# A change to a kernel

A Trainium2 kernel in raw Bass. Each change is traced through the code before it is run; then its result is given, and at the end why.

## The inputs

From the reference program:

~~~python
D_MODEL = 1024
BATCH = 1
SEQ = 512
DEPTH = 2
N_MIXERS = 2
HEAD_DIM = 64
A_Q_HEADS = 12
A_KV_HEADS = 4
A_GROUP = A_Q_HEADS // A_KV_HEADS
WINDOW = 128
BLOCK = 128
SPAN = BLOCK + 2 * WINDOW
B_HEADS = 12
GRID_W = 64
NB_ROWS_MAX = 8
NB_COLS = 16
MEM_HEADS = 4
MEM_LEN = 256
N_BUCKETS = 32
MAX_DISTANCE = 128
D_FF = -(-8 * D_MODEL // (3 * 256)) * 256
RMS_EPS = 1e-6
A_IN = (A_Q_HEADS + 2 * A_KV_HEADS + MEM_HEADS) * HEAD_DIM
B_IN = (3 * B_HEADS + MEM_HEADS) * HEAD_DIM
MIX_WIDTH = (A_Q_HEADS + MEM_HEADS) * HEAD_DIM
NEG = -1e30
DEPTH_2 = 1
CHUNK = 64
RWKV_HEAD_DIM = 64
RWKV_WIDTH = D_MODEL
RWKV_HEADS = RWKV_WIDTH // RWKV_HEAD_DIM
CONV_WIDTH = D_MODEL
CONV_KERNEL = 31
DECAY_LORA = D_MODEL // 16
A_LORA = D_MODEL // 16
V_LORA = D_MODEL // 32
G_LORA = D_MODEL // 8
D_FF_2 = -(-8 * D_MODEL // (3 * 256)) * 256
N_IN_COLS = 3 * RWKV_WIDTH + 2 * CONV_WIDTH + 2 * D_MODEL
LN_EPS = 1e-5
GN_EPS = 64e-5
_drawn_inputs = setup_inputs
def setup_inputs(seed=0):
    out = dict(first_inputs(seed))
    for name, value in second_inputs(seed + 1).items():
        if name != "x":
            out[name + "_2"] = value
    return out
def setup_inputs(seed=0):
    import zlib
    import numpy as np
    out = dict(_drawn_inputs(seed))
    spreads = {}
    factors = {'sink_a': 8.0,
     'post_ffn_norm_2': 3.04,
     'decay_w1_2': 3.373,
     'decay_w2_2': 3.676,
     'gn_w_2': 4.063,
     'gn_b_2': 48.262,
     'conv_b_2': 8.0,
     'conv_ln_b_2': 36.916,
     'conv_ln_w_2': 5.798}
    for name, (base, spread) in spreads.items():
        noise = np.random.default_rng([zlib.crc32(name.encode()), seed]).standard_normal(out[name].shape)
        drawn = base * np.exp(spread * noise) if base else spread * noise
        out[name] = __import__('jax').numpy.asarray(drawn.astype(out[name].dtype))
    for name, factor in factors.items():
        out[name] = (out[name] * factor).astype(out[name].dtype)
    return out
~~~

## The kernel

This version passes the check below. Parts that the changes do not touch are left out, as marked.

~~~python
import numpy as np
import concourse.bass as bass
from concourse import mybir
from contextlib import ExitStack
P = 128
D = 1024
KD = D // P
TOK = 512
NT = TOK // P
HD = 64
HEADS = 12
MEM = 256
# ... lines 13 to 15 left out
RH = D // HD
C = 64
# ... lines 18 to 21 left out
SPAN_A = 384
# ... lines 23 to 28 stand in the diff
        "norm_ffn_pre", "norm_ffn_pre", "norm_ffn_post", "norm_ffn_post",
# ... lines 30 to 38 left out
M_STRICT, M_INCL, M_LOW, M_EYE, M_CENTER, M_BLOCKS, N_MASKS = 0, 1, 2, 4, 5, 7, 8
BS, NB = 16, 4
# ... lines 41 to 43 left out
    half = np.arange(P) // HD
# ... lines 45 to 47 left out
    half, exact = 16, 8
# ... lines 49 to 89 left out
    def __init__(self, src, kc, scale=None, split=False, by_side=False):
        self.src, self.kc, self.scale, self.split, self.by_side = src, kc, scale, split, by_side
# ... lines 92 to 95 left out
def build(nc, t, out, scratch):
# ... lines 97 to 100 left out
    with ctx:
# ... lines 102 to 105 left out
        sg = Signals()
        base = 16512
        cursor = [base]
        def at(name, shape, offset, dt=f32):
            return nc.alloc_sbuf_tensor_at(name, shape, dt, offset=offset)
        def take(name, shape, dt=f32):
# ... lines 112 to 121 left out
        ones_col = take("ones_col", [P, 8])
        eps = take("eps", [P, 8])
        tok_stat = take("tok_stat", [P, 2, 8])
# ... lines 125 to 134 left out
        wa2 = at("wa2", [P, D], o)
        lora_wa = at("lora_wa", [P, TOK], o + 4096)
        lora_g = at("lora_g", [P, TOK], o + 6144)
        cursor[0] = o + 8192
        x_off = cursor[0]
# ... lines 140 to 188 left out
        u_r, u_kk = u_rkk[:, 0, :, :], u_rkk[:, 1, :, :]
        v_first, u_w, u_k, u_b = (at(f"u_{n}", [P, KD, TOK], big + (i + 2) * unit) for i, n in enumerate(("v0", "w", "k", "b")))
        c_hi = at("c_hi", [P, KD, TOK], big + 3 * unit, f32r)
        c_lo = at("c_lo", [P, KD, TOK], big + 2 * unit, f32r)
        u_cum = at("u_cum", [P, KD, TOK], h_off)
# ... lines 194 to 199 left out
        wk = {}
        for n, shape, o in (("mrbk", [P, 2, 2, RH, C], h_off), ("lak", [P, RH, C], big + 2 * unit),
                            ("tri", [P, RH, C], big + 2 * unit + 4096), ("z", [P, 2, 8, C], big + 2 * unit + 8192),
# ... lines 203 to 212 stand in the diff
        y_rstd = at("y_rstd", [P, 64], big + 98304 + 512)
        pick = [at("pick0", [P, 8, HD], big + 98304 + 768, f32r), at("pick1", [P, 8, HD], o_mem + 4096, f32r)]
        rows_hi = at("rows_hi", [P, TOK], x_off + 26624, f32r)
        rows_lo = at("rows_lo", [P, TOK], spread_off, f32r)
        tmp = [at(f"tmp{i}", [P, NC, C + 1], x_off + 2112 * i) for i in range(10)]
# ... lines 218 to 223 stand in the diff
        end = max(ro, ffo + 8192, so + 12288 + 3072 + 2048, big + 98304 + 768 + 2048)
        assert end <= nc.sbuf_usable_end, (end, nc.sbuf_usable_end)
        ps = ctx.enter_context(nc.psum_tensor("ps", [P, 8, 512], f32))
# ... lines 227 to 237 left out
        def cols(w, c0):
# ... lines 239 to 283 left out
        RKV_ORDER = (1, 0, 2)
# ... lines 285 to 295 left out
        for which in RKV_ORDER:
# ... lines 297 to 302 left out
        L = {}
# ... lines 304 to 319 left out
        used, hi_done, lo_done = sg["panel_used"], sg["w_hi_ready"], sg["w_lo_ready"]
# ... lines 321 to 373 left out
        def turned_parts(u, i):
            rows = [m for _, m, _ in u["v"]]
# ... lines 376 to 392 left out
        def wide(p):
            return p < lora.p0 - 6 or p >= L["out2"].p0 + 2
        def oldest_first(slots_of):
            taken, slots = {}, []
            for p in range(len(panels)):
                for i in slots_of(p):
                    taken.setdefault(i, p - 0.5 if p >= 8 else i - 8)
                slot = min(slots_of(p), key=lambda i: taken[i])
# ... lines 401 to 407 stand in the diff
            return same[-1] if same else None
        raw_before = [before(raw_slot, p) for p in range(len(panels))]
# ... lines 410 to 414 left out
        def freed(eng, g):
            eng.wait_ge(bank_free[g % 4], g // 4 + 1)
        LEVELS = (4, 5)
        def place(h):
            return 8 * (h >> 3) + 2 * (h & 3) + (h >> 2 & 1)
        def lab_column(c):
            return 4 * (c >> 1 & 1) + 2 * (c >> 2) + (c & 1)
# ... lines 422 to 428 left out
        products = []
        for j in range(NC // 2):
            first, last = inverse(j, LEVELS[0]), inverse(j, LEVELS[1])
# ... lines 432 to 436 left out
            else:
# ... lines 438 to 443 left out
                products += [("bT", j), ("lv", j), ("kT", j)]
        x0, u0, ys0, x1, u1, ys1 = [(k, i) for i in (NC - 2, NC - 1) for k in ("x", "u", "ys")]
        products += [x0, ("bonus", 0), u0, ("sums", 2), ys0,
# ... lines 447 to 454 stand in the diff
            return (0, 1)
        done_at, out_at, before_at = {}, {}, []
        total, outs = 0, [0] * 8
        for m, product in enumerate(products):
# ... lines 459 to 464 left out
        bank_out = [sg[f"bank_out{i}"] for i in range(8)]
        def bank_clear(eng, bank):
            eng.wait_ge(bank_out[bank], outs[bank])
        def side(block):
            return slice(64 * block, 64 * block + 64)
        def written(eng, product, part=0):
            eng.wait_ge(sg["product_done"], done_at[product, part])
        def half_out(eng, kind, i, part=0):
            m = product_at[(kind, i)]
            if part in parts_of((kind, i)):
                eng.wait_ge(bank_out[2 * slot_of(m) + part], out_at[(kind, i), part])
# ... lines 476 to 487 stand in the diff
                ins = eng.tensor_tensor(below, below, step, ALU.add)
                if k < BS - 2:
                    link(ins)
            return ins
        def spread_blocks(eng, j):
            shape = [P, RH, NB, BS]
            return eng.tensor_tensor(wk["tri"][:, :, :].rearrange("p h (q n) -> p h q n", n=BS),
                                     wk["inv"][:, j, :, :].unsqueeze(2).broadcast_to(shape),
                                     masks[:, M_BLOCKS, 0:NB].unsqueeze(1).unsqueeze(3).broadcast_to(shape), ALU.mult)
        vec_loads = []
        i = 0
        while i < len(VECS):
            name = VECS[i]
            cnt = VECS.count(name)
            if name == "r_k_2":
                rows = t[name][0].rearrange("(c e) n -> c (e n)", e=2)
            else:
                a = t[name] if len(t[name].shape) == 2 else t[name][0]
                rows = a.rearrange("v (c p) -> (v c) p", p=P)
# ... lines 507 to 525 left out
        def cols_of(half):
            return slice(HALF * half, HALF * half + HALF)
# ... lines 528 to 555 left out
        r0 = L["rwkv_out"].g0
        GATE_BANKS = [(r0 + 2 + i) % 4 for i in range(2)]
        Y_SPREAD_BANKS = (4, 5)
# ... lines 559 to 566 stand in the diff
        def scale_by_decay(dve, c):
            d, inv = ps[:, decay_bank(c), :], ps[:, decay_bank(c) + 1, :]
            by_chunk = d.rearrange("p (n t) -> p n t", t=C)
            kk = u_kk[:, c, :].rearrange("p (n t) -> p n t", t=C)
            dve.wait_ge(sg["decay"], 3 * (c + 1))
            nc.vector.tensor_tensor(u_r[:, c, :], u_r[:, c, :], d, ALU.mult)
            dve.wait_ge(sg["b_ready"], c + 1)
            nc.vector.tensor_tensor(kk[:, :, 1:C], kk[:, :, 1:C], by_chunk[:, :, 0:C - 1], ALU.mult)
            nc.vector.scalar_tensor_tensor(u_b[:, c, :], u_b[:, c, :], -1.0, inv, ALU.mult, ALU.mult).then_inc(sg["b_tilde"], 1)
            nc.vector.tensor_tensor(u_k[:, c, :], u_k[:, c, :], inv, ALU.mult).then_inc(sg["k_tilde"], 1)
        @block.sync
        def _(sp):
# ... lines 579 to 581 left out
            for p, pan in enumerate(panels):
# ... lines 583 to 588 left out
                if p == 4:
# ... lines 590 to 592 left out
                    sp.dma_start(sinks[:, :], bass.AP(t["sink_a"].tensor, t["sink_a"].offset, [[0, P], [1, HEADS]])
                                 ).then_inc(sg["sink_loaded"], 16)
                if p == L["z"].p0 + 4:
# ... lines 596 to 603 stand in the diff
                    written(sp, ("z", (NC // 2 - 1, LEVELS[1], 1)))
                if p == L["rwkv_out"].p0 + 6:
                    for par in range(2):
                        sp.wait_ge(sg[f"z_out{par}"], 16 * 3 * KD // 2)
                    product_out(sp, "pairs", (NC // 2 - 1, 1, 1))
                    product_out(sp, "bT", NC // 2 - 1)
                    for c in range(KD):
                        sp.dma_start(u_b[:, c, :], scratch["conv"][c]).then_inc(sg[f"merge_in{c // 2}"], 16)
# ... lines 612 to 679 left out
        def _(pool):
# ... lines 681 to 779 left out
            def b_of(c):
                pool.wait_ge(sg["rk_ready"], c + 1)
                nc.gpsimd.tensor_tensor(u_b[:, c, :], u_b[:, c, :], u_kk[:, c, :], ALU.mult).then_inc(sg["b_ready"], 1)
            for i in range(3 * KD):
# ... lines 784 to 787 left out
                        b_of(c)
# ... lines 789 to 794 stand in the diff
            pool.wait_ge(sg["k_tilde"], KD)
            pool.dma_start(g2[:, :], t["g_2_2"][0]).then_inc(sg["g2_loaded"], 16)
            pool_own = [0]
            def link(ins):
                pool_own[0] += 1
                ins.then_inc(sg["pool_own"], 1)
                pool.wait_ge(sg["pool_own"], pool_own[0])
            for j in range(NC // 2):
# ... lines 803 to 805 left out
                for e in range(2):
                    w = wk["lab"][:, j, 8 * e:8 * e + 8, :]
                    nc.gpsimd.tensor_tensor(w, w, masks[:, M_EYE:M_EYE + 1, :].broadcast_to([P, 8, C]), ALU.add
                                            ).then_inc(sg["lab_eye"], 1)
# ... lines 810 to 816 stand in the diff
            for c in range(KD):
# ... lines 818 to 822 left out
            for c in range(1, KD):
                pool.wait_ge(sg["y_scaled"], c + 1)
                nc.gpsimd.tensor_tensor(u_r[:, c, :], u_r[:, c, :], u_v[:, c, :], ALU.add).then_inc(sg["y_bonus"], 1)
# ... lines 826 to 842 left out
        def _(act):
# ... lines 844 to 846 left out
            def link(ins):
                own[0] += 1
                ins.then_inc(sg["act_own"], 1)
                act.wait_ge(sg["act_own"], own[0])
# ... lines 851 to 890 left out
            def copy_out(name, dst, scale=1.0):
                for i, b in groups(name):
                    nc.scalar.activation(dst(i), ps[:, b, 0:dst(i).free_size()], ACT.Copy,
                                         scale=scale).then_inc(bank_free[b], 1)
# ... lines 895 to 897 left out
            def squares(src, dst, ready, count, width=TOK):
                for c in range(KD):
# ... lines 900 to 914 stand in the diff
                    act.wait_ge(sg["t_ready"], n["t"] + c + 1)
                    nc.scalar.activation(h_hi[:, c, 0:width], src[:, c, 0:width], ACT.Copy,
                                         scale=(gain(c) if gain else 1.0)).then_inc(hh, 1)
                n["t"] += KD
            n["t"] = 0
            def prenorm_late(version, x_count, gain, name, permuted=False):
                act.wait_ge(used, last_reader[version - 1])
# ... lines 922 to 1179 left out
            for i, b in groups("rkv"):
                which, c = RKV_ORDER[i // KD], i % KD
                nc.scalar.activation((u_r, u_k, v_first)[which][:, c, :], ps[:, b, :], ACT.Copy,
                                     scale=omu[:, which, c:c + 1]).then_inc(sg["rkv_own_part"], 1)
# ... lines 1184 to 1202 left out
            def kk_norm_of(p):
                act.wait_ge(sg["kk_sums"], p + 1)
                if p >= 2:
                    act.wait_ge(sg["kk_rec"], p - 1)
# ... lines 1207 to 1219 stand in the diff
                bank = decay_bank(c)
                nc.scalar.activation(ps[:, bank, :], u_cum[:, c, :], ACT.Exp, scale=-DECAY).then_inc(sg["decay"], 1)
                nc.scalar.activation(ps[:, bank + 1, :], u_cum[:, c, :], ACT.Exp, scale=DECAY).then_inc(sg["decay"], 1)
                nc.scalar.activation(decay_end[:, c, :], cum[:, :, C - 1], ACT.Exp, scale=-DECAY).then_inc(sg["decay"], 1)
            def staged(i, b):
                if i >= 2:
                    act.wait_ge(sg[f"z_out{i % 2}"], 16 * (i // 2))
                nc.scalar.activation(z_t[i % 2], ps[:, b, :], ACT.Copy).then_inc(bank_free[b], 1)
            def beside(i):
                if i == 2:
# ... lines 1230 to 1243 stand in the diff
                        conv_high(c - 1)
                if i == max(SILU_SLOTS):
                    conv_high(KD - 1)
                if 0 <= i - KS < NP:
                    kk_of(2 * (i - KS))
# ... lines 1249 to 1257 stand in the diff
                    decay_of(c)
            act.wait_ge(sg["x_out"], 16)
            for i, b in groups("z"):
                staged(i, b)
                beside(i)
            n["t"] += KD
# ... lines 1264 to 1275 stand in the diff
                    src = ps[:, bank, :].rearrange("p (h n) -> p h n", n=C)
                    if kind == "ys" and part == 0:
                        written(act, product)
                        nc.scalar.activation(u_k[:, :, i * C:(i + 1) * C], src, ACT.Square).then_inc(sg["y_sq"], 1)
                        nc.scalar.activation(u_r[:, :, i * C:(i + 1) * C], src, ACT.Copy).then_inc(bank_out[bank], 1)
# ... lines 1281 to 1295 left out
                    if kind == "v":
                        written(act, product, part)
                        for cb in range(2):
                            ins = nc.scalar.activation(wk["uv"][side(1 - cb), i % 2, cb, part::2, :], src[side(1 - cb)], ACT.Copy)
# ... lines 1300 to 1326 left out
            for c in range(KD):
                act.wait_ge(sg["t_ready"], n["t"] + c + 1)
                nc.scalar.activation(h_hi[:, c, :], u_r[:, c, :], ACT.Copy).then_inc(hh, 1)
# ... lines 1330 to 1332 left out
            for c in range(KD):
# ... lines 1334 to 1340 stand in the diff
            for c, b in groups("rwkv_out"):
                act.wait_ge(sg["t_ready"], n["t"] + c + 1)
                nc.scalar.activation(m_hi[:, c, :], u_kk[:, c, :], ACT.Copy).then_inc(hh, 1)
# ... lines 1344 to 1351 left out
        def _(dve):
            n = {"rms": 0, "spread": 0, "hid": 0, "step": 0, "post": 0, "gate": 0, "pre": 0, "scaled": 0}
            own = [0]
            def link(ins):
                own[0] += 1
                ins.then_inc(sg["dve_own"], 1)
                dve.wait_ge(sg["dve_own"], own[0])
# ... lines 1359 to 1732 left out
            for i in range(3 * KD):
                which, c = RKV_ORDER[i // KD], i % KD
# ... lines 1735 to 1741 left out
            def add_up(src, ready):
                acc = ps[:, 6, :]
                for c in range(1, KD):
                    ready(c)
                    a = src[:, 0, :] if c == 1 else acc
                    o = u_w[:, 0, :] if c == KD - 1 else acc
                    ins = nc.vector.tensor_tensor(o, src[:, c, :], a, ALU.add)
# ... lines 1749 to 1762 stand in the diff
                                        ).then_inc(sg["conv_scaled"], 1)
# ... lines 1764 to 1770 left out
            def kk_and_k(c):
                dve.wait_ge(sg["kk_spread"], c + 1)
                nc.vector.scalar_tensor_tensor(u_kk[:, c, :], u_kk[:, c, :], -1.0, ps[:, 5 + c % 2, :], ALU.mult, ALU.mult
                                               ).then_inc(sg["kk_ready"], 1)
# ... lines 1775 to 1777 left out
                link(nc.vector.tensor_tensor(u_k[:, c, :], u_k[:, c, :], a, ALU.mult))
                if c >= 2:
# ... lines 1780 to 1785 stand in the diff
                nc.vector.tensor_tensor(c_lo[:, c, :], u_kk[:, c, :], c_hi[:, c, :].bitcast(f32), ALU.subtract
                                        ).then_inc(hl, 1)
            dve.wait_ge(sg["x_out"], 16)
            for i in range(KS + 1, KS + 8):
                p = i - KS - 3
                if 0 <= p < NP:
                    kk_and_k(2 * p)
# ... lines 1793 to 1816 stand in the diff
                m = masks[:, i:i + 1, :]
                return (m if len(shape) == 3 else m.unsqueeze(1)).broadcast_to(shape)
            def mask4(i, parts):
                m = masks[parts, i:i + 1, :].unsqueeze(1)
# ... lines 1821 to 1827 stand in the diff
                        product_out(dve, "lab", j)
                    if batch:
                        dve.wait_ge(sg["lab_eye"], 8)
                        link(nc.vector.tensor_scalar(by_row, block, chosen, None, ALU.mult))
                        return
                added = by_row if q else masks[:, M_BLOCKS, BS:2 * BS].unsqueeze(1).broadcast_to([P, 2 * RH, BS])
                ins = nc.vector.scalar_tensor_tensor(by_row, block, chosen, added, ALU.mult, ALU.add)
                if q == NB - 1:
                    ins.then_inc(sg["blocks_read"], 1)
                    dve.wait_ge(sg["blocks_read"], batch + 1)
# ... lines 1838 to 1844 stand in the diff
                    gather(1, 0)
                    gather(1, 1)
                if product == ("x", 0):
                    gather(1, 2)
                if product == ("z", (1, LEVELS[0], 0)):
                    gather(1, 3)
                if product == ("z", (1, LEVELS[0], 1)):
                    turn_blocks(1)
                if product == ("ys", 1):
                    dve.wait_ge(sg["blocks_inverted"], 1)
                    blocks_back(1)
# ... lines 1856 to 1884 stand in the diff
                        by_head = ps[:, bank:bank + 2, :].rearrange("p e (c n) -> p e c n", n=2 * C)
                        dst = wk["mrbk"][:, j % 2, cb, 8 * half:8 * half + 8, :].rearrange("p (c e) n -> p e c n", e=2)
                        nc.vector.tensor_tensor(dst, by_head[:, :, :, 0:C], mask4(M_INCL, slice(0, P)), ALU.mult)
                        dst = wk["lak"][side(1 - cb), 8 * half:8 * half + 8, :].rearrange("p (c e) n -> p e c n", e=2)
                        nc.vector.tensor_tensor(dst, by_head[side(1 - cb), :, :, C:2 * C], mask4(M_STRICT, side(1 - cb)), ALU.mult
                                                ).then_inc(bank_out[bank], 1)
# ... lines 1891 to 1975 left out
            for half in range(2):
                spread()
                part = cols_of(half)
                for c in range(KD + 1):
# ... lines 1980 to 1984 left out
                    if c % 2 == 1:
                        dve.wait_ge(sg["post_scaled"], base + KD * half + c)
                        x = x_res[:, c - 1, part]
                        nc.vector.tensor_tensor(x, x, h_out[:, c - 1, part], ALU.add).then_inc(sg["x_new_dve"], 1)
# ... lines 1989 to 1994 left out
# ... lines 1995 to 2003 stand in the diff
                    ins.then_inc(sg["sums_done"], 1)
# ... lines 2005 to 2012 left out
            reader = []
# ... lines 2014 to 2073 left out
            def project(name, width=TOK, between=None, within=None, gates_read=None, begun=False):
                l = L[name]
                if name in PAIRED and not begun:
                    pair_start(name)
                    for k in range(KD):
                        pair_chunk(name, k)
                if gates_read:
                    pe.wait_ge(*gates_read)
                for i in range(2 if name in PAIRED else 0, l.groups - 2 if name in IN_HALVES else l.groups):
                    g = l.g0 + i
                    if g >= 4:
                        freed(pe, g - 4)
                    for q in range(l.per_group):
                        p = l.p0 + i * l.per_group + q
                        pan = panels[p]
                        if p in in_halves:
                            pe.wait_ge(sg["w_hi_half"], in_halves[p])
                            pe.wait_ge(sg["w_lo_half"], in_halves[p])
                        else:
                            pe.wait_ge(hi_done, p + 1)
                            if p in low_in_halves:
                                pe.wait_ge(sg["first_low"], low_in_halves[p])
                            else:
                                pe.wait_ge(lo_done, p + 1)
                        for k in range(pan.kc):
                            if within and k == 4 and i in within:
                                within[i]()
                            if p in in_halves and k == 4:
                                pe.wait_ge(hi_done, p + 1)
                                pe.wait_ge(lo_done, p + 1)
                            if p in low_in_halves and k == 4:
                                pe.wait_ge(lo_done, p + 1)
                            last = three(g, p, k, operand(name, l, k, i, q), slice(0, width), q == 0 and k == 0,
                                         q == l.per_group - 1 and k == pan.kc - 1)
                        last.then_inc(used, 1)
                    if between and i in between:
                        between[i]()
# ... lines 2111 to 2193 left out
            def all_freed(name):
                for g in range(L[name].g1 - 4, L[name].g1):
                    freed(pe, g)
# ... lines 2197 to 2358 left out
            project("lora", between={2: pre_sums}, within={3: lambda: token_spread("t_ready", n["t"])})
            project("conv_in")
# ... lines 2361 to 2384 stand in the diff
                    for j in range(NT):
# ... lines 2386 to 2410 left out
            def beside(i):
# ... lines 2412 to 2418 stand in the diff
                if 0 <= p < NP:
                    rk_sums(2 * p)
                if 0 <= i - KS - 1 < NP:
                    kk_sums(i - KS - 1)
                if 0 <= i - KS - 2 < NP:
                    kk_spread(2 * (i - KS - 2))
# ... lines 2425 to 2467 stand in the diff
                        for e in range(2):
                            dst, at_c = ps[:, banks[e], c % 4 * 2 * C:(c % 4 + 1) * 2 * C], tokens(j, cb)
# ... lines 2470 to 2472 left out
                    last.then_inc(sg["product_done"], 1)
# ... lines 2474 to 2540 left out
                                last = nc.tensor.matmul(ps[side(second), banks[cb], k * C:(k + 1) * C], wk["lab"][side(cb), j, place(h), :],
                                                        wk["tri"][side(cb), place(h), :], start=True, stop=True)
# ... lines 2543 to 2680 left out
def kernel(**inputs):
# ... lines 2682 to 2694 left out
    padded[16:-16] = rpb
# ... lines 2696 to 2702 stand in the diff
    build(nc, t, out, scratch)
    r = run_bass_kernel_spmd(nc, [arrays], core_ids=[0])
    return r.results[0]["out"]
~~~

## The check

Each version is built for the chip and then run in the instruction-level simulator with its race detector on. The run must end, and the outputs must be finite and agree with the reference within bounds. A version can fail by a data race, a semaphore race, a deadlock, NaN or inf, wrong values, a read of memory that it has not written, or a refusal by the build. The simulator fills memory that was never written with NaN and refuses most reads of bytes that still belong to an earlier tile.

## Change 1, to the kernel above

~~~diff
--- before.py
+++ after.py
@@ -23,6 +23,8 @@
 PT_BUFFERS = 6
 SCORE_BUFFERS = 6
 TURN_LAG = 4
+CUM_STAGES = 4
+CUM_SLOTS = (3, 4, 5, 6)
 SPAN_B = 256
 GRID_R, GRID_C = 8, 64
 VECS = ["norm_mem", "norm_mem", "norm_mix_pre", "norm_mix_pre", "norm_mix_post", "norm_mix_post",
@@ -203,10 +205,11 @@
                             ("xx", [P, 2, 8, C], big + 2 * unit + 12288), ("lab", [P, 4, RH, C], raw_off),
                             ("bk", [P, 2, RH, C], x_off), ("triT", [P, 2, 8, C], x_off + 8192),
                             ("triT_last", [P, 2, 8, C], x_off + 12288), ("inv", [P, 4, RH, BS], x_off + 16384),
-                            ("rows", [P, BS, 2, BS], x_off + 20480), ("cols", [P, BS, 2, RH], x_off + 22528),
+                            ("rows", [P, BS, 2, BS], x_off + 20480),
+                            ("cols0", [P, BS, 2, RH], x_off + 12288), ("cols1", [P, BS, 2, RH], x_off + 22528),
                             ("uv", [P, 2, 2, RH, C], big + 3 * unit)):
             wk[n] = at("wk_" + n, shape, o)
-        step_of = at("step_of", [P, 2 * C], x_off + 22528)
+        step_of = [at("step_of0", [P, 2 * C], x_off + 12288), at("step_of1", [P, 2 * C], x_off + 22528)]
         state = at("state", [P, KD, HD], x_off + 24576)
         rk_stat = at("rk_stat", [P, 64], big + 98304)
         y_var = at("y_var", [P, 64], big + 98304 + 256)
@@ -218,6 +221,7 @@
         starts = at("starts", [P, TOK], x_off + 2112 * 10)
         z_stage = at("z_stage", [P, 2, TOK], x_off + 2112 * 10 + 2048)
         g2 = at("g2", [P, D], o_mem)
+        cum_stage = at("cum_stage", [P, CUM_STAGES, TOK], x_off + 2112 * 4)
         gate_t = [u_b[:, i, :] for i in range(2)]
         z_t = [z_stage[:, i, :] for i in range(2)]
         lora_t = [u_b[:, 4 + i, :] for i in range(4)]
@@ -401,7 +405,12 @@
                 taken[slot] = p
                 slots.append(slot)
             return slots
-        raw_slot = oldest_first(lambda p: (1, 2, 3) if wide(p) else (1, 2, 3, 0))
+        def raw_slots(p):
+            if wide(p):
+                return (1, 2, 3)
+            return (2, 3) if LABS_FROM <= p < L["rwkv_out"].p0 + 2 else (1, 2, 3, 0)
+        LABS_FROM = L["conv_out"].p0 + 4
+        raw_slot = oldest_first(raw_slots)
         split_slot = oldest_first(lambda p: (0, 1, 2, 3) if wide(p) else (0, 1))
         def before(slots, p):
             same = [q for q in range(p) if slots[q] == slots[p]]
@@ -447,8 +456,9 @@
                      ("bonus", 1), x1, ("bonus", 2), ("bonus", 3), u1, ("rstd", 0), ys1]
         product_at = {p: m for m, p in enumerate(products)}
         assert len(product_at) == len(products)
+        EARLY = 2
         def slot_of(m):
-            return (m - len(products)) % 4
+            return m + 2 if m < EARLY else (m - len(products)) % 4
         def parts_of(product):
             if product[0] in ("pairs", "z", "turn", "tri", "triT", "x") or product == ("ys", NC - 1):
                 return (0,)
@@ -476,12 +486,12 @@
         def product_out(eng, kind, i):
             half_out(eng, kind, i, 0)
             half_out(eng, kind, i, 1)
-        def block_inverse(eng, link):
+        def block_inverse(eng, link, batch):
             rows = wk["rows"]
             for k in range(1, BS - 1):
                 n = BS - 1 - k
                 shape = [P, n, 2, k]
-                step = step_of[:, 0:2 * n * k].rearrange("p (i q j) -> p i q j", q=2, j=k)
+                step = step_of[batch][:, 0:2 * n * k].rearrange("p (i q j) -> p i q j", q=2, j=k)
                 below = rows[:, k + 1:, :, 0:k]
                 link(eng.tensor_tensor(step, rows[:, k + 1:, :, k:k + 1].broadcast_to(shape),
                                        rows[:, k:k + 1, :, 0:k].broadcast_to(shape), ALU.mult))
@@ -559,8 +569,8 @@
         Y_SUM_BANK, Y_ROW_BANK = 6, 5
         KS = 9
         NP = KD // 2
-        W_SLOTS = {15: (0, 1, 2), 16: (3, 4, 5), 17: (6, 7)}
-        EXP_SLOTS = {17: (0, 1), 18: (2, 3), 19: (4, 5), 20: (6, 7)}
+        EXP_SLOTS = {15: (0, 1), 16: (2, 3), 17: (4, 5), 18: (6, 7)}
+        LAB_SLOT = 4
         SILU_SLOTS = {6: range(3), 7: range(3, 6), 8: range(6, KD)}
         def decay_bank(c):
             return 4 + 2 * (c % 2)
@@ -596,8 +606,12 @@
                     for g in range(L["rkv"].g1 - 4, L["rkv"].g1):
                         freed(sp, g)
                     sp.dma_start(scratch["v"], v_first[:, :, :]).then_inc(sg["v_out"], 16)
-                if p == L["conv_out"].p0 + 5:
+                if p == L["conv_out"].p0 + 4:
                     sp.wait_ge(used, L["z"].p1)
+                    for i in range(2):
+                        sp.wait_ge(sg[f"cum_out{i}"], 16 * KD // CUM_STAGES)
+                    for c in range(0, KD, 2):
+                        sp.dma_start(u_cum[:, c:c + 2, :], scratch["cum"][:, c:c + 2, :]).then_inc(sg[f"merge_in{c // 2}"], 16)
                     sp.wait_ge(sg["v_out"], 16)
                     sp.dma_start(u_v[:, :, :], scratch["v"]).then_inc(sg["v_back"], 16)
                 if p == L["rwkv_out"].p0 + 2:
@@ -789,6 +803,11 @@
                 freed(pool, L["z"].g0 + i)
                 dst = scratch["z"][i] if i < 2 * KD else scratch["conv"][i - 2 * KD]
                 pool.dma_start(dst, z_t[i % 2]).then_inc(sg[f"z_out{i % 2}"], 16)
+                if i in CUM_SLOTS:
+                    c = 2 * CUM_SLOTS.index(i)
+                    pool.wait_ge(sg["cum_ready"], c + 2)
+                    pool.dma_start(scratch["cum"][:, c:c + 2, :], cum_stage[:, c % CUM_STAGES:c % CUM_STAGES + 2, :]
+                                   ).then_inc(sg[f"cum_out{c // 2 % 2}"], 16)
             split_lo(L["rwkv_out"].p0 + 2)
             pool.wait_ge(sg["w_sig"], KD)
             pool.wait_ge(sg["b_tilde"], KD)
@@ -810,7 +829,7 @@
             for j in range(1, NC // 2):
                 if j == 2:
                     pool.wait_ge(sg["blocks_turned"], 2)
-                    block_inverse(nc.gpsimd, link).then_inc(sg["blocks_inverted"], 1)
+                    block_inverse(nc.gpsimd, link, 1).then_inc(sg["blocks_inverted"], 1)
                 pool.wait_ge(sg["blocks_back"], j // 2 + 1)
                 written(pool, ("turn", (j - 1, LEVELS[0], 1)))
                 spread_blocks(nc.gpsimd, j).then_inc(sg["tri_first"], 1)
@@ -900,15 +919,15 @@
                     act.wait_ge(ready, count + c + 1)
                     nc.scalar.activation(dst[:, c, 0:width], src[:, c, 0:width], ACT.Square).then_inc(sg["sq_ready"], 1)
                 n["sq"] += KD
-            def std(which=0, blocks=NT):
+            def std(which=0, blocks=NT, bank=4):
                 n["std"] += 1
                 act.wait_ge(sg["sums_done"], n["std"])
-                nc.scalar.activation(tok_stat[:, 0, 0:blocks], ps[:, 4, 0:blocks], ACT.Sqrt, scale=1.0 / D,
+                nc.scalar.activation(tok_stat[:, 0, 0:blocks], ps[:, bank, 0:blocks], ACT.Sqrt, scale=1.0 / D,
                                      bias=eps[:, which:which + 1]).then_inc(sg["std_ready"], 1)
             def mean():
                 n["std"] += 1
                 act.wait_ge(sg["sums_done"], n["std"])
-                nc.scalar.activation(tok_stat[:, 1, 0:NT], ps[:, 4, 0:NT], ACT.Copy, scale=1.0 / D
+                nc.scalar.activation(tok_stat[:, 1, 0:NT], ps[:, 5, 0:NT], ACT.Copy, scale=1.0 / D
                                      ).then_inc(sg["row_ready"], 1)
             def high(version, src, gain=None, width=TOK):
                 for c in range(KD):
@@ -1207,13 +1226,14 @@
                 nc.scalar.activation(head_stat[:, p % 2, 0, :], ps[:, 4, 0:16], ACT.Sqrt).then_inc(sg["kk_norm"], 1)
             def w_of(c):
                 act.wait_ge(sg["pre_w"], c + 1)
-                act.wait_ge(used, L["z"].p1)
-                nc.scalar.activation(u_cum[:, c, :], ps[:, 4 + c % 3, :], ACT.Sigmoid,
+                if c >= CUM_STAGES:
+                    act.wait_ge(sg[f"cum_out{c // 2 % 2}"], 16 * (c // CUM_STAGES))
+                nc.scalar.activation(cum_stage[:, c % CUM_STAGES, :], ps[:, 4, :], ACT.Sigmoid,
                                      bias=vec("decay_w0_2", c)).then_inc(sg["w_sig"], 1)
             def decay_of(c):
-                act.wait_ge(sg["w_sig"], KD)
+                act.wait_ge(sg["kk_ready"], KD)
                 act.wait_ge(sg["rk_kept"], 1)
-                act.wait_ge(sg["cum_ready"], c + 1)
+                act.wait_ge(sg[f"merge_in{c // 2}"], 16)
                 if c >= 2:
                     act.wait_ge(sg["k_tilde"], c - 1)
                 cum = u_cum[:, c, :].rearrange("p (n t) -> p n t", t=C)
@@ -1230,14 +1250,16 @@
                     mean()
                 if 2 <= i < 2 + KD // 2:
                     a_of(2 * (i - 2))
+                    w_of(2 * (i - 2))
                 if i == 3:
                     for c in range(KD):
                         act.wait_ge(sg["conv_centered"], c + 1)
                         nc.scalar.activation(u_w[:, c, :], u_kk[:, c, :], ACT.Square).then_inc(sg["conv_sq"], 1)
                 if i == 4:
-                    std(1)
+                    std(1, bank=5)
                 if 2 <= i < 2 + KD // 2:
                     a_of(2 * (i - 2) + 1)
+                    w_of(2 * (i - 2) + 1)
                 for c in SILU_SLOTS.get(i, ()):
                     silu_of(c)
                     if c:
@@ -1249,9 +1271,7 @@
                     kk_of(2 * (i - KS) + 1)
                 if 0 <= i - KS - 1 < NP:
                     kk_norm_of(i - KS - 1)
-                for c in W_SLOTS.get(i, ()):
-                    w_of(c)
-                if i == max(W_SLOTS):
+                if i == min(EXP_SLOTS):
                     act.wait_ge(sg["rk_sums"], KD)
                     nc.scalar.activation(rk_stat[:, :], ps[:, 7, 0:8 * KD], ACT.Copy).then_inc(sg["rk_kept"], 1)
                 for c in EXP_SLOTS.get(i, ()):
@@ -1264,12 +1284,12 @@
             for i, b in groups("conv_out"):
                 staged(2 * KD + i, b)
                 beside(2 * KD + i)
-            act.wait_ge(sg["x_out"], 16)
-            for par in range(2):
-                act.wait_ge(sg[f"z_out{par}"], 16 * 3 * KD // 2)
             nc.scalar.activation(eps[:, 7:8], eps[:, 0:1], ACT.Sqrt)
             for m, (kind, i) in enumerate(products):
                 slot = slot_of(m)
+                if kind == "rows":
+                    for par in range(2):
+                        act.wait_ge(sg[f"z_out{par}"], 16 * 3 * KD // 2)
                 for part in parts_of((kind, i)):
                     bank = 2 * slot + part
                     product = (kind, i)
@@ -1334,7 +1354,7 @@
                 if c == 1:
                     split_hi(L["rwkv_out"].p0 + 4)
                 if c % 2 == 0:
-                    act.wait_ge(sg[f"merge_in{c // 2}"], 16 * 6)
+                    act.wait_ge(sg[f"merge_in{c // 2}"], 16 * (1 + 6))
                 for gate in (u_kk, u_w):
                     nc.scalar.activation(gate[:, c, :], gate[:, c, :], ACT.Sigmoid).then_inc(sg["z_sig"], 1)
             act.wait_ge(hl, parts_before(11))
@@ -1749,14 +1769,25 @@
                     if c < KD - 1:
                         link(ins)
                 ins.then_inc(sg["conv_sum"], 1)
+            def cum_of(c):
+                if c == 0:
+                    dve.wait_ge(sg["starts_loaded"], 16)
+                dve.wait_ge(sg["w_sig"], c + 1)
+                w = cum_stage[:, c % CUM_STAGES, :]
+                nc.vector.tensor_tensor_scan(w, starts[:, :], w, 0.0, ALU.mult, ALU.add).then_inc(sg["cum_ready"], 1)
             dve.wait_ge(sg["conv_step"], len(conv_steps))
             add_up(u_kk, lambda c: None)
             spread()
             for c in range(KD):
                 nc.vector.tensor_tensor(u_kk[:, c, :], u_kk[:, c, :], ps[:, 5, :], ALU.subtract
                                         ).then_inc(sg["conv_centered"], 1)
+            for c in range(3):
+                cum_of(c)
             add_up(u_w, lambda c: dve.wait_ge(sg["conv_sq"], c + 1))
+            cum_of(3)
+            cum_of(4)
             rstd()
+            cum_of(5)
             spread()
             for c in range(KD):
                 nc.vector.tensor_tensor(u_kk[:, c, :], u_kk[:, c, :], ps[:, 5, :], ALU.mult
@@ -1780,6 +1811,8 @@
                     dve.wait_ge(sg["rk_sums"], c - 1)
                 nc.vector.scalar_tensor_tensor(b, u_r[:, c, :], vec("r_k_2", c), u_k[:, c, :], ALU.mult, ALU.mult
                                                ).then_inc(sg["rk_ready"], 1)
+            cum_of(6)
+            cum_of(7)
             dve.wait_ge(sg["v_out"], 16)
             for c in range(KD):
                 dve.wait_ge(hh, parts_before(9) + c + 1)
@@ -1793,24 +1826,12 @@
                     kk_and_k(2 * p + 1)
                 if 0 <= i - KS - 1 < NP:
                     kk_inverse(i - KS - 1)
-            dve.wait_ge(sg["starts_loaded"], 16)
-            for c in range(KD):
-                dve.wait_ge(sg["w_sig"], c + 1)
-                nc.vector.tensor_tensor_scan(u_cum[:, c, :], starts[:, :], u_cum[:, c, :], 0.0, ALU.mult, ALU.add
-                                             ).then_inc(sg["cum_ready"], 1)
-            for c in range(KD):
-                scale_by_decay(dve, c)
-            dve.wait_ge(sg["x_out"], 16)
-            dve.wait_ge(sg["b_tilde"], KD)
-            for par in range(2):
-                dve.wait_ge(sg[f"z_out{par}"], 16 * 3 * KD // 2)
-            nc.vector.memset(state[:, :, :], 0.0).then_inc(sg["state_clear"], 1)
-            dve.wait_ge(sg["w_sig"], KD)
-            for row in (rows_hi, rows_lo):
-                nc.vector.tensor_scalar(row[:, :], u_r[:, 0, :], 0.0, None, ALU.mult).then_inc(sg["head_rows_clear"], 1)
+            nc.vector.tensor_scalar(rows_lo[:, :], u_r[:, 0, :], 0.0, None, ALU.mult).then_inc(sg["head_rows_clear"], 1)
             for i in range(2):
                 nc.vector.tensor_copy(pick[i][:, :, :], ident[:, 8 * i:8 * i + 8].unsqueeze(2).broadcast_to([P, 8, HD])
                                       ).then_inc(sg["pick_ready"], 1)
+            for c in range(KD):
+                scale_by_decay(dve, c)
             def heads(bank):
                 return ps[:, bank, :].rearrange("p (h n) -> p h n", n=C)
             def mask(i, shape):
@@ -1821,7 +1842,7 @@
                 return m.broadcast_to([m.shape[0], 2, 4, C])
             def gather(batch, q):
                 lab = wk["lab"][:, 2 * batch:2 * batch + 2, :, :].rearrange("p j h n -> p (j h) n")
-                by_row = wk["cols"][:, :, :, :].rearrange("p t j h -> p (j h) t")
+                by_row = wk[f"cols{batch}"][:, :, :, :].rearrange("p t j h -> p (j h) t")
                 block, chosen = lab[:, :, q * BS:q * BS + BS], masks[:, M_BLOCKS, q:q + 1]
                 if q == 0:
                     for j in (2 * batch, 2 * batch + 1):
@@ -1838,7 +1859,7 @@
                 else:
                     link(ins)
             def turn_blocks(batch):
-                nc.vector.transpose(wk["rows"][:, :, :, :], wk["cols"][:, :, :, :]).then_inc(sg["blocks_turned"], 1)
+                nc.vector.transpose(wk["rows"][:, :, :, :], wk[f"cols{batch}"][:, :, :, :]).then_inc(sg["blocks_turned"], 1)
                 dve.wait_ge(sg["blocks_turned"], batch + 1)
             def beside(product):
                 if product == ("z", (0, LEVELS[1], 1)):
@@ -1856,29 +1877,42 @@
             def blocks_back(batch):
                 nc.vector.transpose(wk["inv"][:, 2 * batch:2 * batch + 2, :, :].rearrange("p j h n -> p n j h"),
                                     wk["rows"][:, :, :, :].rearrange("p i q j -> p j q i")).then_inc(sg["blocks_back"], 1)
+            def lab_out(m, part):
+                j, bank = products[m][1], 2 * slot_of(m) + part
+                written(dve, ("lab", j), part)
+                dst = wk["lab"][:, j, :, :].rearrange("p (g e b) n -> p e b g n", e=2, b=2)[:, part]
+                nc.vector.tensor_tensor(dst, ps[:, bank, :].rearrange("p (b g n) -> p b g n", b=2, n=C),
+                                        mask(M_STRICT, [P, 2, 4, C]), ALU.mult).then_inc(bank_out[bank], 1)
+            dve.wait_ge(sg["b_tilde"], KD)
+            dve.wait_ge(lo_done, max(p for p in range(L["rwkv_out"].p0 + 2) if raw_slot[p] in (0, 1)) + 1)
+            for m in range(EARLY):
+                for part in range(2):
+                    lab_out(m, part)
+            for q in range(NB):
+                gather(0, q)
+            turn_blocks(0)
+            link(block_inverse(nc.vector, link, 0))
+            blocks_back(0)
+            dve.wait_ge(sg["blocks_back"], 1)
+            dve.wait_ge(used, L["conv_out"].p1)
+            spread_blocks(nc.vector, 0).then_inc(sg["tri_first"], 1)
+            for par in range(2):
+                dve.wait_ge(sg[f"z_out{par}"], 16 * 3 * KD // 2)
+            nc.vector.memset(state[:, :, :], 0.0).then_inc(sg["state_clear"], 1)
+            nc.vector.tensor_scalar(rows_hi[:, :], state[:, :, :].rearrange("p c n -> p (c n)"), 0.0, None, ALU.mult
+                                    ).then_inc(sg["head_rows_clear"], 1)
             dve.wait_ge(sg["state_clear"], 1)
             dve.wait_ge(lo_done, L["rwkv_out"].p0 + 2)
             for m, (kind, i) in enumerate(products):
+                if m < EARLY:
+                    continue
                 slot = slot_of(m)
                 for part in parts_of((kind, i)):
                     bank = 2 * slot + part
                     product = (kind, i)
                     two = ps[:, 2 * slot:2 * slot + 2, 0:4 * C]
                     if kind == "lab":
-                        written(dve, product, part)
-                        dst = wk["lab"][:, i, :, :].rearrange("p (g e b) n -> p e b g n", e=2, b=2)[:, part]
-                        nc.vector.tensor_tensor(dst, ps[:, bank, :].rearrange("p (b g n) -> p b g n", b=2, n=C),
-                                                mask(M_STRICT, [P, 2, 4, C]), ALU.mult).then_inc(bank_out[bank], 1)
-                        if i % 2 and part:
-                            batch = i // 2
-                            if batch == 0:
-                                for q in range(NB):
-                                    gather(batch, q)
-                                turn_blocks(batch)
-                                link(block_inverse(nc.vector, link))
-                                blocks_back(batch)
-                                dve.wait_ge(sg["blocks_back"], 1)
-                                spread_blocks(nc.vector, 0).then_inc(sg["tri_first"], 1)
+                        lab_out(m, part)
                     elif kind == "pairs":
                         j, cb, half = i
                         written(dve, product)
@@ -1995,9 +2029,9 @@
         @block.tensor
         def _(pe):
             n = {"sum": 0, "hid": 0, "post": 0, "t": 0, "copies": 0, "sq": 0, "step": 0, "out": 0, "pre": 0}
-            def chunk_sums(src, first, last, blocks=NT):
+            def chunk_sums(src, first, last, blocks=NT, bank=4):
                 for j in range(blocks):
-                    ins = nc.tensor.matmul(ps[:, 4, j:j + 1], src[:, j * P:(j + 1) * P], ones_col[:, 0:1],
+                    ins = nc.tensor.matmul(ps[:, bank, j:j + 1], src[:, j * P:(j + 1) * P], ones_col[:, 0:1],
                                            start=(first and j == 0), stop=(last and j == blocks - 1))
                 if last:
                     n["sum"] += 1
@@ -2361,24 +2395,24 @@
             project("rkv")
             def conv_sums(count):
                 pe.wait_ge(sg["conv_sum"], count)
-                chunk_sums(u_w[:, 0, :], True, True)
-            def pre_a(c):
+                chunk_sums(u_w[:, 0, :], True, True, bank=5)
+            def pre_a_and_w(c):
                 if c == 0:
                     pe.wait_ge(sg["w2a2_loaded"], 16 * 2)
                     pe.wait_ge(sg["lora_ready"], 2)
                 else:
                     pe.wait_ge(sg["a_ready"], c)
-                nc.tensor.matmul(ps[:, 7, :], wa2[64:128, c * P:(c + 1) * P], lora_wa[64:128, :], start=True, stop=True
-                                 ).then_inc(sg["pre_a"], 1)
-            def pre_w(c):
-                if c == 0:
-                    pe.wait_ge(sg["kk_ready"], KD)
-                if c >= 3:
-                    pe.wait_ge(sg["w_sig"], c - 2)
-                nc.tensor.matmul(ps[:, 4 + c % 3, :], wa2[0:64, c * P:(c + 1) * P], lora_wa[0:64, :], start=True, stop=True
-                                 ).then_inc(sg["pre_w"], 1)
+                    pe.wait_ge(sg["w_sig"], c)
+                for half in range(2):
+                    part = cols_of(half)
+                    a = nc.tensor.matmul(ps[:, 7, part], wa2[64:128, c * P:(c + 1) * P], lora_wa[64:128, part], start=True, stop=True)
+                    w = nc.tensor.matmul(ps[:, 4, part], wa2[0:64, c * P:(c + 1) * P], lora_wa[0:64, part], start=True, stop=True)
+                a.then_inc(sg["pre_a"], 1)
+                w.then_inc(sg["pre_w"], 1)
             def kk_sums(p):
                 pe.wait_ge(sg["kk_sq"], 2 * p + 2)
+                if not p:
+                    pe.wait_ge(sg["w_sig"], KD)
                 if p:
                     pe.wait_ge(sg["kk_norm"], p)
                 for e in range(2):
@@ -2412,7 +2446,7 @@
                 if i == 2:
                     conv_sums(1)
                 if 2 <= i < 2 + KD // 2:
-                    pre_a(2 * (i - 2))
+                    pre_a_and_w(2 * (i - 2))
                 if i == 5:
                     token_spread("conv_scaled", KD)
                 p = i - KS - 3
@@ -2425,43 +2459,47 @@
                     kk_spread(2 * (i - KS - 2) + 1)
                 if 0 <= p < NP:
                     rk_sums(2 * p + 1)
-                for c in W_SLOTS.get(i, ()):
-                    pre_w(c)
             def inside(i):
                 if i == 3:
                     token_spread("conv_centered", KD)
                 if i == 5:
                     conv_sums(2)
-                pre_a(2 * (i - 3) + 1)
+                pre_a_and_w(2 * (i - 3) + 1)
             project("z", between={i: (lambda i=i: beside(i)) for i in range(2 * KD)},
                     within={i: (lambda i=i: inside(i)) for i in range(3, 3 + KD // 2)})
-            project("conv_out", between={i: (lambda i=i: beside(2 * KD + i)) for i in range(KD)})
-            pe.wait_ge(*reader[0])
-            pe.wait_ge(sg["w_sig"], KD)
-            pe.wait_ge(sg["b_tilde"], KD)
-            pe.wait_ge(sg["k_tilde"], KD)
-            all_freed("conv_out")
             def tokens(j, cb):
                 return slice((2 * j + cb) * C, (2 * j + cb + 1) * C)
+            def lab_product(j, banks):
+                for c in range(KD):
+                    column = slice(lab_column(c) * C, lab_column(c) * C + C)
+                    for e in range(2):
+                        for cb in range(2):
+                            last = nc.tensor.matmul(ps[side(cb), banks[e], column], u_b[side(e), c, tokens(j, cb)],
+                                                    u_kk[side(e), c, tokens(j, cb)], start=True, stop=True)
+                        if c == KD - 1:
+                            last.then_inc(sg["product_done"], 1)
+            def early_labs():
+                pe.wait_ge(sg["b_tilde"], KD)
+                pe.wait_ge(sg["k_tilde"], KD)
+                for m in range(EARLY):
+                    lab_product(products[m][1], (2 * slot_of(m), 2 * slot_of(m) + 1))
+            project("conv_out", between={LAB_SLOT: early_labs})
+            pe.wait_ge(*reader[0])
+            all_freed("conv_out")
             def spread_of_heads(c, bank):
                 two = pick[c // 4][:, 2 * (c % 4):2 * (c % 4) + 2, :].rearrange("p e n -> p (e n)")
                 nc.tensor.matmul(ps[:, bank, :], two, rows_hi[:, :], start=True, stop=False)
                 return nc.tensor.matmul(ps[:, bank, :], two, rows_lo[:, :], start=False, stop=True)
             for m, (kind, i) in enumerate(products):
+                if m < EARLY:
+                    continue
                 slot = slot_of(m)
                 banks = (2 * slot, 2 * slot + 1)
                 for bank, count in zip(banks, before_at[m]):
                     if count:
                         pe.wait_ge(bank_out[bank], count)
                 if kind == "lab":
-                    for c in range(KD):
-                        column = slice(lab_column(c) * C, lab_column(c) * C + C)
-                        for e in range(2):
-                            for cb in range(2):
-                                last = nc.tensor.matmul(ps[side(cb), banks[e], column], u_b[side(e), c, tokens(i, cb)],
-                                                        u_kk[side(e), c, tokens(i, cb)], start=True, stop=True)
-                            if c == KD - 1:
-                                last.then_inc(sg["product_done"], 1)
+                    lab_product(i, banks)
                 elif kind == "pairs":
                     j, cb, half = i
                     for c in range(4 * half, 4 * half + 4):
@@ -2696,7 +2734,7 @@
     arrays["in_rpb"] = padded
     t["rpb"] = nc.dram_tensor("in_rpb", padded.shape, f32, kind="ExternalInput").ap()
     scratch = {}
-    for name, shape in (("tvec", (HEADS, 16, 512)), ("rpb_rows", (16, 8 * (HEADS * 8 * 31 + 16) + 16)), ("x", (P, KD, TOK)), ("z", (2 * KD, P, TOK)), ("v", (P, KD, TOK)),
+    for name, shape in (("tvec", (HEADS, 16, 512)), ("rpb_rows", (16, 8 * (HEADS * 8 * 31 + 16) + 16)), ("x", (P, KD, TOK)), ("z", (2 * KD, P, TOK)), ("v", (P, KD, TOK)), ("cum", (P, KD, TOK)),
                         ("conv", (KD, P, TOK))):
         scratch[name] = nc.dram_tensor("scratch_" + name, shape, f32, kind="Internal").ap()
     out = nc.dram_tensor("out", (1, TOK, D), f32, kind="ExternalOutput").ap()
~~~

### Trace

1. The hunks, in order:
   - Constants: `CUM_STAGES`, `CUM_SLOTS`.
   - Layout: `cols` becomes `cols0`/`cols1`, `step_of` becomes a pair, and `cum_stage` appears at `x_off + 8448`.
   - Slots: `raw_slots` limits some panels to raw slots 2 and 3; `EARLY = 2` sends the first two products to slots 2 and 3.
   - `block_inverse` takes a batch. `W_SLOTS` goes, `EXP_SLOTS` moves to 15..18, `LAB_SLOT` is 4.
   - SP: `scratch["cum"]` is reloaded into `u_cum`, counted on `merge_in`.
   - Pool: `cum_stage` is stored to scratch on `cum_out0/1`.
   - ACT: `std` takes a bank (5 for `std(1)`) and `mean` reads bank 5; `w_of` reads bank 4 into `cum_stage`; `decay_of` waits `kk_ready` and `merge_in`; the z waits move to `rows`; the merge count becomes 7.
   - DVE: `cum_of` is spread out; the row and pick setup moves; the early labs and batch 0 inversion come first; then `state` and `rows_hi`.
   - PE: `chunk_sums` takes a bank, `pre_a_and_w` and `early_labs` are new.
   - A new DRAM scratch, `cum`.

2. Layout. `cum_stage` is 4 x 2048 = 8192 bytes, `x_off` +8448..16640. `cols0` is 16·2·16·4 = 2048 bytes at +12288, inside stages 1 and 2; `inv` at +16384 meets the end of stage 3. Can DVE write `cols0` while a store still reads the stage? SP waits `cum_out{i}` for `16 * KD // CUM_STAGES` = 32 on both before the reload, ACT's `decay_of` waits `merge_in`, and DVE waits `decay`. The chain orders them. `step_of0` overlies `cols0`, but its first use follows the wait on `blocks_turned`. Its widest step is 2·7·8 = 112 of 128 elements. Closed.

3. Stage reuse. c = 0..3 need no wait. c = 4 waits `cum_out0` at 16, which is the store of c = 0, 1. c = 6 waits `cum_out1` at 16, the store of 2, 3. The second store on each semaphore depends on `cum_ready` 6 or 8, so it comes after those waits. The last stores bring both semaphores to 32. No increment can stand in for another.

4. Is there a cycle in the z phase? At i = 3 ACT does w 2, the squares, then w 3. DVE runs `cum_of(0..2)` after centring, which needs `w_sig` 3, given before the squares. The second `add_up` needs the squares, `cum_of(3)` needs w 3, and `cum_of(4)` needs w 4, which needs `cum_out0` from `cum_ready` 2. ACT's `std(1)` at i = 4 needs `conv_sums(2)` in PE's group 5, ahead of which pre 4 stands, needing `a_ready` and `w_sig` 4. `cum_of(5)` needs w 5, after `std(1)`, which does not need `rstd`. Pool's waits at i = 3..6 are `cum_ready` 2, 4, 6, 8. No cycle appears. The panel splitting that SP relies on to reach `conv_out.p0 + 4` is left out.

5. PSUM. Bank 4 takes `pre_w`: PE waits `w_sig` c before writing c, and `kk_sums(0)` waits `w_sig` 8. Sums move to bank 5: `conv_sums(2)` waits the second `conv_sum`, issued after the centring that reads bank 5 on DVE's strict FIFO. ACT's exps reach banks 4 to 7 only after `kk_ready` 8 and its own copy of bank 7. The early labs use banks 4..7, and PE waits `b_tilde` and `k_tilde` 8, by which the decays have been read. Closed.

6. Early labs on DVE. `lab_out` writes `wk["lab"]` over raw slots after a wait on `lo_done` for the panels of slots 0 and 1. `gather(0, 0)` waits `lab_eye` 8; gathers are linked, the last through `blocks_read`. `blocks_back(0)` is followed by a wait on its semaphore before `spread_blocks` reads `inv`. `tri` lies in `c_lo`'s region, and `dve.wait_ge(used, L["conv_out"].p1)` closes PE's reads of it.

7. `rows_lo` now reads `u_r[:, 0, :]` before scaling. Its spread buffer was last read by DVE itself, in `lora_out`; DVE has since waited, in `lora_mix`, on the `bank_free` increments of those reads. `pick1` precedes the scaling too; any lora operand under it would be finished, since `cum_of(7)` waited `w_sig` 8 and that follows all of `pre_a_and_w`.

8. The state setup now reads:

   `nc.vector.memset(state[:, :, :], 0.0).then_inc(sg["state_clear"], 1)`
   `nc.vector.tensor_scalar(rows_hi[:, :], state[:, :, :].rearrange("p c n -> p (c n)"), 0.0, None, ALU.mult`
   `dve.wait_ge(sg["state_clear"], 1)`

   `state` is [P, 8, 64], 2048 bytes at +24576. The multiply reads all 512 columns that the memset has just written. Is there a wait between them? The two lines are neighbours, and the `state_clear` wait stands after the multiply. The old multiply read `u_r[:, 0, :]`, whose last write was far earlier.

9. Does the engine's queue order close this? The Trainium skill's VectorE page says that the flush after each Vector operation does not make a same-engine read-after-write safe: consecutive operations without a semaphore were measured to read stale data, the tail columns of a just-written tile among them. The kernel's own `link`, which waits on `dve_own` between dependent DVE operations, guards exactly this. Nothing guards the new pair. Multiplying by 0 would hide stale finite bytes, but the accesses remain unordered. The destination, `rows_hi` at +26624, overlaps the end of `z_stage` (to +27264), and the `z_out` waits above it close that part.

10. Remaining places. `merge_in` per pair gains one reload of 16, matching `16 * (1 + 6)`. `cum` is declared in the scratch list with shape (P, KD, TOK), matching both slices. The DMA into `u_cum` waits `used` at `L["z"].p1`. ACT's `z_out` waits before `rows` cover what was removed from its loop head.

11. Weighing: the pipeline changes close as far as the printed lines go. The unordered memset and read of `state` on DVE is present on every schedule, and the race detector is expected to report it. A hang through the unprinted panel splitting is only possible. The forecast is a data race on `state`.

Verdict before the run: it fails with a data race (chance of passing: 8 in 100).

### Result

The version failed with a data race.

~~~text
RaceCondition: Single-core race (core 0)
READ(state_143) without proper synchronization with prior op WRITE(state_143) which is DVE instruction #1335, but this READ is only synchronized with DVE instructions through #1333.
Prior Instruction I-8556 : DVE Memset wait:S[z_out1]>=192 out=[dt.float32@state_143_set:[[512, 128], [1, 512]]] mode=Const constant=0  update:S[state_clear]++1
Current Instruction I-8557 : DVE TensorScalarPtr out=[dt.float32r@rows_hi_149_set:[[512, 128], [1, 512]]] in=[dt.float32@state_143_set:[[512, 128], [1, 512]], 0] op0=AluOpType.mult reverse0=False op1=AluOpType.bypass reverse1=False apply_transpose=False is_tensor_scalar_addr=False is_scalar_tensor_tensor=False is_tensor_tensor_scan=False negate_second_output=False  update:S[head_rows_clear]++1
  F
~~~

## Trying a fix

Steps 8 and 9 found this fault: DVE instruction I-8557 reads `state_143` with synchronization only through #1333, while memset I-8556 is #1335. The wait on `state_clear` has to stand between them. Moving the printed wait there suffices; no other printed place shows the slip.

~~~diff
--- before.py
+++ after.py
@@ -1900,7 +1900,7 @@
                 dve.wait_ge(sg[f"z_out{par}"], 16 * 3 * KD // 2)
             nc.vector.memset(state[:, :, :], 0.0).then_inc(sg["state_clear"], 1)
+            dve.wait_ge(sg["state_clear"], 1)
             nc.vector.tensor_scalar(rows_hi[:, :], state[:, :, :].rearrange("p c n -> p (c n)"), 0.0, None, ALU.mult
                                     ).then_inc(sg["head_rows_clear"], 1)
-            dve.wait_ge(sg["state_clear"], 1)
             dve.wait_ge(lo_done, L["rwkv_out"].p0 + 2)
             for m, (kind, i) in enumerate(products):
~~~

The wait on `state_clear` is met by the memset's own increment, so the multiply reads only finished zeros and no cycle arises. Counts and space stay the same, and `head_rows_clear` still rises twice. The remaining risk is a second fault that the first hid: the product loop, the merge and the left-out readers of `rows_hi` come later. The traced waits there close, so a pass is likelier than not. Chance of passing: 80 in 100.

The patched version passed the check.

The run confirms that moving the one wait clears the reported race and that no further fault shows in the simulator; the patched version was not run on a chip. The patch cures the fault, since the multiply now starts after the memset has completed. It gives up only the chance for those two neighbours to overlap and keeps the whole change. The printed code shows no other place to mend.

## Why change 1 failed

The deciding rule follows from the Trainium skill's VectorE page: a Vector read of what the Vector engine has just written needs a wait on the writer's completion or an explicit drain between them. Before the change nothing between the memset and the late `state_clear` wait touched `state`.

On a chip the read could be stale; multiplying by 0.0 hides finite old bytes, so harm would need NaN or inf among them, which the printed lines do not settle.

The trace in hindsight. The forecast was right. Steps 8 and 9 decided it, and both hold. Recounts agree: `state` is 8·64·4 = 2048 bytes at +24576, `rows_hi` runs from +26624, and `z_stage` ends at 21120 + 2048 + 4096 = 27264. The stage is 8192 bytes from +8448 to +16640, and the widest step is 2·7·8 = 112. One claim of step 6 is false: `gather(0, 0)` does not wait `lab_eye` 8. That wait stands under `if batch:`, so only batch 1 reaches it; the batch 0 gather waits through `product_out(dve, "lab", j)` for j = 0 and 1. Step 10 is too broad: the `x_out` wait removed from ACT's loop head is covered by ACT's earlier `act.wait_ge(sg["x_out"], 16)` ahead of the z groups, not by the `z_out` waits. Neither slip touches the forecast. Steps 4 and 11 left the panel splitting open, and step 7 left open what lies under `pick1`. The patched version differs from the failing one only in the place of one wait and passed, so those doubts are settled for the simulator, not for a chip.

To carry over. When a change gives an instruction a new source, find the last write of that source and check that a wait that implies the completion of that write, or for a writer on the same engine an explicit drain, stands before the read, even when the writer is the preceding instruction on the same engine.
